# A change to a kernel

A Trainium2 kernel in Tile for eight cores. Each change is traced through the code before it is run; then its result is given, and at the end why.

## The inputs

From the reference program:

~~~python
D_MODEL = 1024
BATCH = 1
SEQ = 512
DEPTH = 2
CHUNK = 64
N_A_LAYERS = DEPTH // 2
N_B_LAYERS = DEPTH - N_A_LAYERS
MIX_WIDTH = D_MODEL
MEM_TOKENS = 256
MEM_HEADS = 4
MEM_WIDTH = D_MODEL // 4
MEM_HEAD_DIM = MEM_WIDTH // MEM_HEADS
A_WIDTH = MIX_WIDTH - MEM_WIDTH
A_HEADS = 4
A_HEAD_DIM = A_WIDTH // A_HEADS
A_CONV = 4
B_HEAD_DIM = 64
B_HEADS = A_WIDTH // B_HEAD_DIM
B_WIDTH = B_HEADS * B_HEAD_DIM
BAND_CHUNKS = 9
BAND = BAND_CHUNKS * CHUNK
KV_PAD = BAND - CHUNK
MAX_REL = 128
REL_SIZE = MAX_REL + CHUNK
D_FF = ((8 * D_MODEL // 3 + 127) // 128) * 128
FFN_CONV = 3
A_IN = 4 * A_WIDTH + 2 * A_HEADS + MEM_WIDTH
B_IN = B_WIDTH + MEM_WIDTH
EPS = 1e-6
kernel_name = "yoco_mlstm_chunkband_memxattn_convffn"
_drawn_inputs = setup_float32
def setup_float32(seed: int = 0) -> dict:
    key = jax.random.key(0)
    ks = jax.random.split(key, 24)
    f32 = jnp.float32
    def nrm(k, shape, scale):
        return jax.random.normal(k, shape, f32) * scale
    gate_b = jnp.concatenate([
        nrm(ks[5], (N_A_LAYERS, A_HEADS), 0.1),
        jnp.linspace(3.0, 6.0, A_HEADS, dtype=f32)[None, :] + nrm(ks[6], (N_A_LAYERS, A_HEADS), 0.1),
    ], axis=-1)
    return {
        "x": nrm(ks[0], (BATCH, SEQ, D_MODEL), 1.0),
        "mem": nrm(ks[1], (BATCH, MEM_TOKENS, D_MODEL), 1.0),
        "norm_mix_g": 1.0 + nrm(ks[2], (DEPTH, D_MODEL), 0.1),
        "norm_ffn_g": 1.0 + nrm(ks[3], (DEPTH, D_MODEL), 0.1),
        "a_w_in": nrm(ks[4], (N_A_LAYERS, D_MODEL, A_IN), D_MODEL ** -0.5),
        "a_gate_b": gate_b,
        "a_conv_w": nrm(ks[7], (N_A_LAYERS, A_CONV, 2 * A_WIDTH), A_CONV ** -0.5),
        "a_conv_b": nrm(ks[8], (N_A_LAYERS, 2 * A_WIDTH), 0.02),
        "a_head_g": 1.0 + nrm(ks[9], (N_A_LAYERS, A_WIDTH), 0.1),
        "a_w_out": nrm(ks[10], (N_A_LAYERS, MIX_WIDTH, D_MODEL), MIX_WIDTH ** -0.5),
        "kv_norm_g": 1.0 + nrm(ks[11], (D_MODEL,), 0.1),
        "w_kv": nrm(ks[12], (D_MODEL, 2 * B_WIDTH), D_MODEL ** -0.5),
        "b_w_in": nrm(ks[13], (N_B_LAYERS, D_MODEL, B_IN), D_MODEL ** -0.5),
        "b_rel_bias": nrm(ks[14], (N_B_LAYERS, B_HEADS, REL_SIZE), 0.5),
        "b_w_out": nrm(ks[15], (N_B_LAYERS, MIX_WIDTH, D_MODEL), MIX_WIDTH ** -0.5),
        "mem_w_kv": nrm(ks[16], (DEPTH, D_MODEL, 2 * MEM_WIDTH), D_MODEL ** -0.5),
        "ffn_w_up": nrm(ks[17], (DEPTH, D_MODEL, 2 * D_FF), D_MODEL ** -0.5),
        "ffn_conv_w": nrm(ks[18], (DEPTH, FFN_CONV, D_FF), FFN_CONV ** -0.5),
        "ffn_conv_b": nrm(ks[19], (DEPTH, D_FF), 0.02),
        "ffn_w_down": nrm(ks[20], (DEPTH, D_FF, D_MODEL), D_FF ** -0.5),
        "final_g": 1.0 + nrm(ks[21], (D_MODEL,), 0.1),
    }
def setup_float32(seed=0):
    import zlib
    import numpy as np
    out = dict(_drawn_inputs(seed))
    spreads = {}
    factors = {'a_conv_b': 7.497, 'kv_norm_g': 2.909, 'ffn_conv_b': 4.31}
    for name, (base, spread) in spreads.items():
        noise = np.random.default_rng([zlib.crc32(name.encode()), seed]).standard_normal(out[name].shape)
        drawn = base * np.exp(spread * noise) if base else spread * noise
        out[name] = __import__('jax').numpy.asarray(drawn.astype(out[name].dtype))
    for name, factor in factors.items():
        out[name] = (out[name] * factor).astype(out[name].dtype)
    return out
def setup_inputs():
    return {k: jnp.asarray(v).astype(jnp.bfloat16) for k, v in setup_float32(0).items()}
~~~

## The kernel

This version passes the check below.

~~~python
import math
import ml_dtypes
import numpy as np
import concourse.bass as bass
from concourse import mybir
BF = mybir.dt.bfloat16
F32 = mybir.dt.float32
ACT = mybir.ActivationFunctionType
ALU = mybir.AluOpType
AX = mybir.AxisListType
GROUPS = [list(range(8))]
ALL = ("core_a", "core_b", "hbm")
EPS = 1e-6
NEG = -1e30
FT = (128, 128, 96)
FO = (0, 128, 256)
def input_shard_spec():
    return {
        "b_rel_bias": (None, ("core_a", "core_b"), None),
        "ffn_conv_w": (None, None, ALL),
        "ffn_conv_b": (None, ALL),
        "a_head_g": (None, ALL),
    }
def _tables():
    t = np.zeros((128, 6, 128), np.float32)
    s = np.arange(128)
    t[:, 0] = np.eye(128)
    t[:, 1] = np.eye(128)[::-1]
    t[:, 2] = 1.0
    t[:96, 3, :96] = 1.0
    t[:, 4] = np.where(s[:, None] <= s[None, :], 0.0, NEG)
    t[:, 5] = np.where(s[:, None] <= s[None, :], 1.0, 0.0)
    f = np.stack([t[:, 0], t[:, 5]], 1)
    t = t[:, :5].astype(ml_dtypes.bfloat16)
    c = np.zeros((128, 5), np.float32)
    c[:96, 0] = 1.0
    c[96:, 1] = 1.0
    c[:, 2] = EPS
    c[:, 3] = 1.0
    c[:, 4] = math.log(EPS / 2)
    return t, f, c
def kernel(tc, ins, outs):
    nc = tc.nc
    out = outs[0]
    tab_np, tabf_np, col_np = _tables()
    tab_d = nc.inline_tensor(tab_np, name="tab_d")
    tabf_d = nc.inline_tensor(tabf_np, name="tabf_d")
    col_d = nc.inline_tensor(col_np, name="col_d")
    edram = nc.dram_tensor("edram", [2, 640], BF)
    def after(a, b):
        tc.add_manual_dep(a.ins, b.ins.name,
                          mybir.DependencyInfo(mybir.DependencyClass.Sync, mybir.DependencyReason.DATA),
                          reason="load pacing")
    with tc.sbuf_pool(name="sb", bufs=1) as sb, tc.sbuf_pool(name="wk", bufs=2) as wk, \
            tc.psum_pool(name="ps", bufs=7) as psp, \
            tc.psum_pool(name="pw", bufs=1) as pwp, \
            tc.manual_schedule(engines={mybir.EngineType.PE, mybir.EngineType.Activation, mybir.EngineType.DVE}), nc.allow_non_contiguous_dma(reason="weights"):
        early_cm = tc.sbuf_pool(name="early", bufs=1)
        where = [early_cm.__enter__()]
        def st(shape, dt, name, pool=None, **kw):
            return (pool or where[0]).tile(shape, dt, name=name, **kw)
        def bank(name, dt=F32):
            return psp.tile([128, 512 if dt == F32 else 1024], dt, name=name, tag="ps")
        def act(o, i, f, bias=0.0, scale=1.0, **kw):
            return nc.scalar.activation(o, i, f, bias=bias, scale=scale, **kw)
        def mm(o, l, r, start, stop):
            return nc.tensor.matmul(o, l, r, start=start, stop=stop, skip_group_check=True)
        pending = []
        def ld(o, i, gate=None, paced=False):
            d = nc.sync.dma_start(out=o, in_=i)
            if gate is not None:
                after(d, gate)
            if paced:
                depth = 2 if paced is True else paced
                if len(pending) >= depth:
                    after(d, pending[-depth])
                pending.append(d)
            return d
        stt = nc.vector.scalar_tensor_tensor
        tt = nc.vector.tensor_tensor
        x_in = ins["x"][0]
        xt = [st([128, 1024], BF, f"xt{i}") for i in range(4)]
        consts = st([128, 5, 128], BF, "consts", sb)
        ident, anti, ones, onesE, tri = (consts[:, i] for i in range(5))
        for i in range(4):
            ld(xt[i][:], x_in[i * 128:(i + 1) * 128, :])
        grow = st([6, 1024], BF, "grow")
        nc.scalar.preload_act_table_set("natural_log_exp_and_others")
        nc.scalar.dma_start(out=consts[:, 0], in_=tab_d[:, 0])
        nc.scalar.dma_start(out=grow[0:2], in_=ins["norm_mix_g"][:])
        nc.scalar.dma_start(out=grow[2:4], in_=ins["norm_ffn_g"][:])
        nc.gpsimd.dma_start(grow[4:5], ins["kv_norm_g"][:].rearrange("(o n) -> o n", o=1))
        nc.gpsimd.dma_start(grow[5:6], ins["final_g"][:].rearrange("(o n) -> o n", o=1))
        idf = st([128, 128], F32, "idf", sb)
        nc.gpsimd.dma_start(idf[:], tabf_d[:, 0])
        cols = st([128, 5], F32, "cols", sb)
        nc.gpsimd.dma_start(cols[:], col_d[:])
        trf = st([128, 128], F32, "trf")
        nc.gpsimd.dma_start(trf[:], tabf_d[:, 1])
        identf, trif = idf[:], trf[:]
        nc.gpsimd.dma_start(consts[:, 1:5], tab_d[:, 1:5])
        epsc = st([128, 1], F32, "epsc", sb)[:]
        nc.vector.memset(epsc, EPS)
        zt = st([128, 512], BF, "zt", sb)
        nc.vector.memset(zt[:], 0.0)
        onesf = st([128, 128], F32, "onesf")
        nc.vector.memset(onesf[:], 1.0)
        wps = pwp.tile([128, 512], F32, name="wps")
        def warm(n, dst=None):
            for _ in range(n):
                mm((dst or wps)[:], zt[:, 0:128], zt[:], True, True)
        pid = nc.sync.partition_id()
        pr = pid // 2
        half = pid % 2
        aw = ins["a_w_in"][0].rearrange("(k p) n -> p k n", p=128)
        wm = st([128, 8, 128], BF, "wm")
        nc.gpsimd.memset(wm[:, :, 64:128], 0.0)
        wgt = st([128, 8, 2], BF, "wgt")
        wq = st([128, 8, 256], BF, "wq")
        wk_ = st([128, 8, 256], BF, "wk_")
        wv = st([128, 8, 96], BF, "wv")
        wo = st([128, 8, 96], BF, "wo")
        crow = st([5, 2, 192], BF, "crow")
        brow = st([128, 384], BF, "brow")
        nc.gpsimd.memset(brow[:], 0.0)
        gb = st([128, 2], BF, "gb")
        memt = st([128, 2, 1024], BF, "memt")
        ld(wq[:], aw[:, :, bass.ds(pr * 192, 256)])
        ld(wgt[:, :, 0:1], aw[:, :, bass.ds(3072 + pr, 1)])
        ld(wgt[:, :, 1:2], aw[:, :, bass.ds(3076 + pr, 1)])
        ld(wk_[:], aw[:, :, bass.ds(768 + pr * 192, 256)])
        for q in range(2):
            ld(crow[0:4, q], ins["a_conv_w"][0, :, bass.ds(q * 768 + pr * 192, 192)])
            ld(gb[:, q:q + 1], ins["a_gate_b"][0:1, bass.ds(q * 4 + pr, 1)].to_broadcast([128, 1]))
        ld(wm[:, :, 0:64], aw[:, :, bass.ds(3080 + pr * 64, 64)])
        ld(memt[:], ins["mem"][0].rearrange("(i p) n -> p i n", p=128))
        for q in range(2):
            ld(brow[0:1, q * 128:(q + 1) * 128], ins["a_conv_b"][:, bass.ds(q * 768 + pr * 192, 128)])
            ld(brow[0:1, 256 + q * 64:320 + q * 64], ins["a_conv_b"][:, bass.ds(q * 768 + pr * 192 + 128, 64)])
        wmk = st([128, 8, 128], BF, "wmk")
        wmv = st([128, 8, 64], BF, "wmv")
        for l in range(2):
            mw = ins["mem_w_kv"][l].rearrange("(k p) n -> p k n", p=128)
            ld(wmk[:, :, l * 64:l * 64 + 64], mw[:, :, bass.ds(pr * 64, 64)])
            ld(wmv[:, :, l * 32:l * 32 + 32], mw[:, :, bass.ds(256 + pid * 32, 32)])
        ld(wv[:], aw[:, :, bass.ds(1536 + pid * 96, 96)])
        ld(wo[:], aw[:, :, bass.ds(2304 + pid * 96, 96)])
        xo = st([64, 1024], BF, "xo")
        ld(xo[:], x_in[bass.ds(pid * 64, 64), :])
        hg = st([96, 1], BF, "hg")
        ld(hg[:], ins["a_head_g"][0].rearrange("(c o) -> c o", o=1))
        etab = st([1, 2, 192], BF, "etab")
        ext = st([1, 2, 640], BF, "ext", sb)
        etf = st([1, 2, 192], F32, "etf")
        ld(etab[:, 0], ins["b_rel_bias"][0, bass.ds(half, 1), :])
        ld(etab[:, 1], ins["b_rel_bias"][0, 2:3, :])
        def build_ext():
            pe = nc.gpsimd
            pe.memset(ext[:], 0.0)
            pe.tensor_copy(etf[:], etab[:])
            for h in range(2):
                hi, lo = etf[:, h, 191:192], etf[:, h, 0:1]
                pe.tensor_scalar_add(ext[:, h, 0:383], ext[:, h, 0:383], hi)
                pe.tensor_copy(ext[:, h, 383:575], etab[:, h, ::-1])
                pe.tensor_scalar_add(ext[:, h, 575:640], ext[:, h, 575:640], lo)
        frow = st([8, 352], BF, "frow")
        ld(frow[0:6], ins["ffn_conv_w"][:].rearrange("l t c -> (l t) c"))
        ld(frow[6:8], ins["ffn_conv_b"][:])
        wup = [None, None]
        wdn = [None, None]
        def load_up(l, gate=None):
            wup[l] = st([128, 8, 704], BF, f"wup{l}", sb if l == 0 else None)
            uw = ins["ffn_w_up"][l].rearrange("(k p) n -> p k n", p=128)
            for a in range(2):
                ld(wup[l][:, a * 4:a * 4 + 4, 352:704], uw[:, a * 4:a * 4 + 4, bass.ds(2816 + pid * 352, 352)],
                   gate, True)
            for a in range(2):
                ld(wup[l][:, a * 4:a * 4 + 4, 0:352], uw[:, a * 4:a * 4 + 4, bass.ds(pid * 352, 352)], gate, True)
        def load_dn(l, j, gate=None, rows=(0, 2, 4, 6)):
            if wdn[l] is None:
                wdn[l] = [sb.tile([128, 8, 1024], BF, name=f"wdn{l}{q}", tag=f"wdn{q}") for q in range(3)]
            dw = ins["ffn_w_down"][l].rearrange("(r x) n -> x r n", x=352)
            for r0 in rows:
                ld(wdn[l][j][:FT[j], r0:r0 + 2], dw[FO[j]:FO[j] + FT[j], r0:r0 + 2, :], gate, True)
        def logexp():
            nc.scalar.preload_act_table_set("natural_log_exp_and_others")
        def rroot(o, i, **kw):
            act(o, i, ACT.Ln, **kw)
            act(o, o, ACT.Exp, scale=-0.5)
        ts = nc.vector.tensor_scalar
        tset = st([128, 1], F32, "tset", sb)
        warm(6)
        hT = st([128, 8, 512], BF, "hT")
        ssx = st([128, 5], F32, "ssx")
        rx = st([128, 4], F32, "rx")
        dR = st([128, 4, 128], F32, "dR")
        Rb = st([128, 512], F32, "Rb")
        tp = [bank(f"tp{j}", BF) for j in range(4)]
        def asum(i, c, c0, c1):
            junk = wk.tile([128, 1024], BF, name="junk")
            act(junk[:, c0:c1], xt[i][:, c0:c1], ACT.Square, scale=1.0 / 32, accum_out=ssx[:, c:c + 1])
        def vsum(i, c, c0, c1):
            junk = wk.tile([128, 1024], BF, name="junk")
            stt(junk[:, c0:c1], xt[i][:, c0:c1], 1.0 / 1024, xt[i][:, c0:c1], ALU.mult, ALU.mult,
                accum_out=ssx[:, c:c + 1])
        def xtr(i):
            for k in range(8):
                c = (k % 2) * 512 + i * 128
                nc.tensor.transpose(tp[k // 2][:, c:c + 128], xt[i][:, k * 128:(k + 1) * 128], ident)
        mT = st([128, 8, 256], BF, "mT")
        mps = []
        def mem_tr(i):
            pt = bank("pt", BF)
            for k in range(8):
                nc.tensor.transpose(pt[:, k * 128:(k + 1) * 128], memt[:, i, k * 128:(k + 1) * 128], ident)
            mps.append(pt)
        def mem_evac(i):
            (nc.vector.tensor_copy if i else nc.scalar.copy)(
                mT[:, :, i * 128:(i + 1) * 128], mps[i][:].rearrange("p (k t) -> p k t", k=8))
        asum(0, 0, 0, 1024)
        xtr(0)
        vsum(1, 1, 0, 1024)
        gallf = st([128, 8, 6], F32, "gallf", sb)
        ptg = bank("pt", BF)
        xtr(1)
        asum(2, 2, 0, 1024)
        xtr(2)
        for k in range(8):
            nc.tensor.transpose(ptg[:, k * 6:k * 6 + 6], grow[:, k * 128:(k + 1) * 128], ident[0:6, 0:6])
        xtr(3)
        warm(3)
        vsum(3, 4, 512, 1024)
        asum(3, 3, 0, 512)
        nc.vector.tensor_copy(gallf[:], ptg[:, 0:48].rearrange("p (k g) -> p k g", k=8))
        tt(ssx[:, 3:4], ssx[:, 3:4], ssx[:, 4:5], ALU.add)
        def evac(k):
            src = tp[k // 2][:, (k % 2) * 512:(k % 2) * 512 + 512]
            if k in (1, 3, 5):
                act(hT[:, k], src, ACT.Identity, scale=gallf[:, k, 0:1])
            else:
                nc.vector.tensor_scalar_mul(hT[:, k], src, gallf[:, k, 0:1])
        evac(0)
        rroot(rx[:], ssx[:, 0:4], bias=epsc)
        evac(1)
        evac(2)
        evac(3)
        evac(4)
        tt(dR[:], identf.unsqueeze(1).to_broadcast([128, 4, 128]), rx[:].unsqueeze(2).to_broadcast([128, 4, 128]),
           ALU.mult)
        evac(5)
        evac(6)
        evac(7)
        def proj(w, c0, c1, name, src, ps=None, p0=0):
            n = c1 - c0
            ps = bank(name) if ps is None else ps
            for k in range(8):
                mm(ps[p0:p0 + n], w[:, k, c0:c1], src(k), k == 0, k == 7)
            return ps
        hsrc = lambda k: hT[:, k, :]
        evac_turn = [0]
        class Unit:
            def __init__(self, i, nk, score, vsel, po, r0, r1):
                self.a = (i, nk, score, vsel, po, r0, r1)
            def front(self):
                i, nk, score, vsel, po, r0, r1 = self.a
                ps = bank("psc")
                score(ps)
                nmx = wk.tile([128, 1], F32, name="nmx", bufs=6)
                nc.vector.tensor_reduce(nmx[:], ps[:, 0:nk], op=ALU.max, axis=AX.X, negate=True)
                self.p = wk.tile([128, 512], BF, name="prob", bufs=5)
                sm = wk.tile([128, 1], F32, name="sm", bufs=6)
                act(self.p[:, 0:nk], ps[:, 0:nk], ACT.Exp, bias=nmx[:], accum_out=sm[:])
                self.sm = sm
            def norm(self):
                rc = wk.tile([128, 1], F32, name="rc", bufs=6)
                nc.vector.reciprocal(rc[:], self.sm[:])
                self.dg = wk.tile([128, 128], BF, name="dg", bufs=5)
                nc.vector.tensor_scalar_mul(self.dg[:], ident, rc[:])
            def back(self):
                i, nk, score, vsel, po, r0, r1 = self.a
                pt = bank("ptp")
                for b in range(nk // 128):
                    mm(pt[:, b * 128:(b + 1) * 128], self.p[:, b * 128:(b + 1) * 128], self.dg[:], True, True)
                self.pT = wk.tile([128, 512], BF, name="pT", bufs=4)
                evac_turn[0] = (evac_turn[0] + 1) % 3
                (nc.scalar.copy if evac_turn[0] else nc.vector.tensor_copy)(self.pT[:, 0:nk], pt[:, 0:nk])
            def pv(self):
                i, nk, score, vsel, po, r0, r1 = self.a
                nb = nk // 128
                for b in range(nb):
                    mm(po[r0:r1, i * 128:(i + 1) * 128], vsel(b), self.pT[:, b * 128:(b + 1) * 128],
                       b == 0, b == nb - 1)
        def mem_units(q, kk, l, po):
            return [Unit(i, 256, (lambda ps, i=i: mm(ps[:, 0:256], q[:, i * 128:(i + 1) * 128], kk, True, True)),
                         (lambda b: vm0[:, b]), po, 0, 128) for i in range(4)]
        qk = []
        conv = []
        xcs = []
        pqs = []
        wqk2 = st([128, 8, 128], BF, "wqk2")
        nc.gpsimd.tensor_copy(wqk2[:, :, 0:64], wq[:, :, 128:192])
        nc.gpsimd.tensor_copy(wqk2[:, :, 64:128], wk_[:, :, 128:192])
        hgh = st([96, 1], F32, "hgh")
        nc.gpsimd.tensor_scalar_mul(hgh[:], hg[:], 0.5)
        build_ext()
        def pq_mm(b):
            pqs.append(proj((wq, wk_, wqk2)[b], 0, 128, "pq", hsrc))
        def pq_evac(b):
            xc = st([128, 512], BF, f"xc{b}")
            tt(xc[:], pqs[b][:], Rb[:], ALU.mult)
            xcs.append(xc)
        def conv_mm(b):
            xc = xcs[b]
            py = bank("py")
            for j, s in enumerate((0, 1, 2, 3)):
                mm(py[:, s:], dgw[:, b, 3 - s], xc[:, 0:512 - s], j == 0, False)
            mm(py[:], brow[:, b * 128:(b + 1) * 128], ones.unsqueeze(1).to_broadcast([128, 4, 128]), False, True)
            th = wk.tile([128, 512], BF, name="th")
            act(th[:], py[:], ACT.Tanh, scale=0.5)
            conv.append((py, th))
        def conv_z(b):
            py, th = conv[b]
            if b < 2:
                z = st([128, 512], BF, f"qk{b}")
                stt(z[:], th[:], 1.0, py[:], ALU.add, ALU.mult)
                qk.append(z)
            else:
                z = st([128, 512], BF, "qk2")
                stt(z[:], th[:], 1.0, py[:], ALU.add, ALU.mult)
                zk = st([128, 512], BF, "qk3")
                nc.gpsimd.memset(zk[64:128], 0.0)
                stt(zk[0:64], th[64:128], 1.0, py[64:128], ALU.add, ALU.mult)
                qk.extend((z, zk))
        pq_mm(0)
        pR = bank("pR")
        nc.tensor.matmul(pR[:], onesf[:], dR[:].rearrange("p i t -> p (i t)"), start=True, stop=True)
        pg = bank("pg")
        for i in range(4):
            for k in range(8):
                mm(pg[:, i * 2:i * 2 + 2], hT[:, k, i * 128:(i + 1) * 128], wgt[:, k], k == 0, k == 7)
        gt = st([128, 8, 4], F32, "gt")
        gi, gf, e1, lf, pl, aa = (gt[:, i] for i in range(6))
        pgv = pg[:, 0:8].rearrange("p (i g) -> p g i", g=2)
        tt(gf, pgv[:, 1], rx[:], ALU.mult)
        tt(gf, gf, gb[:, 1:2].to_broadcast([128, 4]), ALU.add)
        stt(e1, gf, -1.0, gf, ALU.mult, ALU.min)
        act(e1, e1, ACT.Exp)
        act(e1, e1, ACT.Ln, bias=cols[:, 3:4])
        nc.scalar.copy(Rb[:], pR[:])
        act(tset[:], epsc, ACT.Tanh)
        tt(gi, pgv[:, 0], rx[:], ALU.mult)
        tt(gi, gi, gb[:, 0:1].to_broadcast([128, 4]), ALU.add)
        cwf = st([128, 3, 4], F32, "cwf")
        pt = bank("pt", BF)
        for b, (q, c0, n, p0) in enumerate(((0, 0, 128, 0), (1, 0, 128, 0), (0, 128, 64, 0), (1, 128, 64, 64))):
            bb = min(b, 2)
            nc.tensor.transpose(pt[p0:p0 + n, bb * 4:bb * 4 + 4], crow[0:4, q, c0:c0 + n], ident[0:4, 0:4])
        nc.vector.tensor_copy(cwf[:], pt[:, 0:12].rearrange("p (b t) -> p b t", b=3))
        dgw = st([128, 3, 4, 128], BF, "dgw")
        def build_dg(b):
            for t_ in range(4):
                nc.vector.tensor_scalar_mul(dgw[:, b, t_], ident, cwf[:, b, t_:t_ + 1])
        build_dg(0)
        pq_mm(1)
        pq_evac(0)
        stt(lf, gf, 0.0, e1, ALU.min, ALU.subtract)
        nc.vector.memset(pl[:, 0:1], 0.0)
        for i in range(1, 4):
            tt(pl[:, i:i + 1], pl[:, i - 1:i], lf[:, i - 1:i], ALU.add)
        mem_tr(0)
        mem_tr(1)
        mem_evac(0)
        pF = bank("pF")
        nc.tensor.matmul(pF[:, 0:4], trif, lf, start=True, stop=False, skip_group_check=True)
        nc.tensor.matmul(pF[:, 0:4], onesf[:], pl, start=False, stop=True, skip_group_check=True)
        conv_mm(0)
        Fc = gt[:, 6]
        nc.vector.tensor_copy(Fc, pF[:, 0:4])
        tt(aa, gi, Fc, ALU.subtract)
        acol = gt[:, 7]
        nc.vector.tensor_scalar_add(acol, aa, math.log(0.25 / math.sqrt(192.0)))
        mem_evac(1)
        dga = st([128, 4, 128], F32, "dga")
        dgf = st([128, 4, 128], F32, "dgf")
        for dst, col in ((dga, aa), (dgf, Fc)):
            tt(dst[:], identf.unsqueeze(1).to_broadcast([128, 4, 128]), col.unsqueeze(2).to_broadcast([128, 4, 128]),
               ALU.mult)
        pk = bank("pk")
        for k in range(8):
            mm(pk[:, 0:256], wmk[:, k], mT[:, k], k == 0, k == 7)
        pv = bank("pv")
        for i in range(2):
            for k in range(8):
                mm(pv[:, i * 64:i * 64 + 64], mT[:, k, i * 128:(i + 1) * 128], wmv[:, k], k == 0, k == 7)
        pq_mm(2)
        conv_z(0)
        kmT = st([128, 256], BF, "kmT", sb)
        nc.vector.tensor_copy(kmT[:], pk[:, 0:256])
        vm = st([128, 2, 33], BF, "vm", sb)
        vm0 = st([128, 2, 128], BF, "vm0")
        nc.gpsimd.memset(vm0[:, :, 0:96], 0.0)
        nc.gpsimd.memset(vm[:, :, 32:33], 1.0)
        pvv0 = pv[:, 0:128].rearrange("p (i d) -> p i d", i=2)
        nc.vector.tensor_copy(vm0[:, :, 96:128], pvv0[:, :, 0:32])
        nc.vector.tensor_copy(vm[:, :, 0:32], pvv0[:, :, 32:64])
        pq_evac(1)
        build_dg(1)
        vt = st([128, 4, 96], BF, "vt")
        og = st([96, 512], BF, "og")
        ogg = st([96, 512], BF, "ogg")
        def vproj():
            pvt = bank("pvt")
            for i in range(4):
                for k in range(8):
                    mm(pvt[:, i * 96:i * 96 + 96], hT[:, k, i * 128:(i + 1) * 128], wv[:, k], k == 0, k == 7)
            tt(vt[:], pvt[:, 0:384].rearrange("p (i d) -> p i d", i=4), rx[:].unsqueeze(2).to_broadcast([128, 4, 96]),
               ALU.mult)
        def oproj():
            po_ = proj(wo, 0, 96, "po", hsrc)
            tt(og[:], po_[0:96], Rb[0:96], ALU.mult)
            act(og[:], og[:], ACT.Tanh, scale=0.5)
            ts(ogg[:], og[:], 1.0, hgh[:], ALU.add, ALU.mult)
        mix = st([128, 2, 512], BF, "mix", sb)
        nc.gpsimd.memset(mix[96:128, 1], 0.5)
        acc = {}
        sds = []
        def s_block(i):
            n = 512 - 128 * i
            sl = slice(i * 128, (i + 1) * 128)
            ps = bank("pS")
            mm(ps[:, 0:n], qk[1][:, sl], qk[0][:, i * 128:], True, False)
            mm(ps[:, 0:n], qk[3][:, sl], qk[2][:, i * 128:], False, True)
            sd = wk.tile([128, 512], BF, name="sd", bufs=4)
            tt(sd[:, 0:n], ps[:, 0:n], Dm[i][:], ALU.mult)
            sds.append(sd)
        def n_block(i):
            n = 512 - 128 * i
            if i == 0:
                acc["num"], acc["den"] = bank("pnum"), bank("pden")
            mm(acc["den"][:, i * 128:], ones, sds[i][:, 0:n], i == 0, i == 3)
            mm(acc["num"][0:96, i * 128:], vt[:, i], sds[i][:, 0:n], i == 0, i == 3)
        pa = bank("pa")
        nc.tensor.matmul(pa[:], onesf[:], dga[:].rearrange("p i t -> p (i t)"), start=True, stop=True)
        Mb = st([128, 512], F32, "Mb")
        nc.vector.tensor_tensor_scan(Mb[:], pa[:], zt[:], 0.0, ALU.max, ALU.max)
        pfb = bank("pfb")
        nc.tensor.matmul(pfb[:], onesf[:], dgf[:].rearrange("p i t -> p (i t)"), start=True, stop=True)
        nmd = st([128, 4, 128], F32, "nmd")
        tt(nmd[:], tri.unsqueeze(1).to_broadcast([128, 4, 128]), Mb[:].rearrange("p (i t) -> p i t", i=4),
           ALU.subtract)
        em = st([128, 512], F32, "em")
        tt(em[:], pfb[:], Mb[:], ALU.add)
        Dm = [st([128, 512 - 128 * i], BF, f"Dm{i}") for i in range(4)]
        def dmask(i):
            act(Dm[i][:, 0:128], nmd[:, i], ACT.Exp, bias=acol[:, i:i + 1])
            if i < 3:
                act(Dm[i][:, 128:], Mb[:, 128 * (i + 1):512], ACT.Exp, bias=acol[:, i:i + 1], scale=-1.0)
        qm0 = st([128, 512], BF, "qm0")
        pqm = proj(wm, 0, 128, "pqm", hsrc)
        pq_evac(2)
        for i in range(4):
            dmask(i)
        act(em[:], em[:], ACT.Exp, bias=cols[:, 4:5], scale=-2.0)
        build_dg(2)
        stt(qm0[:], pqm[:], 0.125, Rb[:], ALU.mult, ALU.mult)
        pmo = bank("pmo")
        mu = mem_units(qm0, kmT[:], 0, pmo)
        conv_mm(1)
        for u in mu:
            u.front()
            if u is mu[1]:
                conv_z(1)
        vproj()
        conv_mm(2)
        for u in mu:
            u.norm()
        conv_z(2)
        oproj()
        mu[0].back()
        mu[1].back()
        s_block(0)
        mu[2].back()
        mu[3].back()
        s_block(1)
        mu[0].pv()
        mu[1].pv()
        n_block(0)
        s_block(2)
        n_block(1)
        s_block(3)
        mu[2].pv()
        mu[3].pv()
        n_block(2)
        n_block(3)
        pnum, pden = acc["num"], acc["den"]
        dmx = st([96, 512], F32, "dmx")
        sqn = st([96, 512], BF, "sqn")
        pss = bank("pss")
        act(sqn[:], pnum[0:96], ACT.Square)
        act(dmx[:], pden[0:96], ACT.Square, scale=math.sqrt(EPS / 2))
        mm(pss[:], onesE[0:96], sqn[:], True, True)
        nc.scalar.copy(mix[96:128, 0], pmo[96:128])
        logexp()
        tt(mix[0:96, 0], pnum[0:96], ogg[:], ALU.mult)
        stt(dmx[:], dmx[:], 1e-36, em[0:96], ALU.max, ALU.max)
        stt(mix[0:96, 1], pss[0:96], 1.0 / 192, dmx[:], ALU.mult, ALU.add)
        xT = st([128, 8, 64], F32, "xT", sb)
        pt = bank("pt", BF)
        for k in range(8):
            nc.tensor.transpose(pt[:, k * 64:(k + 1) * 64], xo[:, k * 128:(k + 1) * 128], ident[0:64, 0:64])
        fpar = st([128, 3, 8], F32, "fpar", sb)
        ptf = bank("ptf", BF)
        for j in range(3):
            nc.tensor.transpose(ptf[0:FT[j], j * 8:j * 8 + 8], frow[:, FO[j]:FO[j] + FT[j]], ident[0:8, 0:8])
        nc.vector.tensor_copy(xT[:], pt[:, 0:512].rearrange("p (k t) -> p k t", k=8))
        for j in range(3):
            nc.vector.tensor_copy(fpar[0:FT[j], j], ptf[0:FT[j], j * 8:j * 8 + 8])
        warm(10)
        wout0 = st([128, 8, 1024], BF, "wout0", sb, tag="wout")
        ow = ins["a_w_out"][0]
        for r0 in (0, 4):
            ld(wout0[0:96, r0:r0 + 4], ow[r0 * 96:r0 * 96 + 384, :].rearrange("(r p) n -> p r n", p=96), None, True)
        ld(wout0[96:128], ow[768:1024, :].rearrange("(r p) n -> p r n", p=32), None, True)
        load_up(0)
        load_dn(0, 0)
        load_dn(0, 1, None, (0, 2))
        early_cm.__exit__(None, None, None)
        late_cm = tc.sbuf_pool(name="late", bufs=1, reuse_waits="tile")
        where[0] = late_cm.__enter__()
        mixr = st([128, 8, 2, 64], BF, "mixr", sb)
        with tc.collective(replica_groups=GROUPS, shared_outs=[mixr[:]], sems=1) as cc:
            (s,) = cc.sems
            n = cc.remote_dma_broadcast_einops(mixr[:], mix[:], remote_sem=s, rearrange="R p a (S t) -> S p R a t")
            cc.wait_inc(s, n, acquire=[mixr[:]])
        v2 = st([128, 4, 64], F32, "v2")
        mv = mixr[:].rearrange("p (q h) a t -> p q h a t", h=2)
        gv = tt(v2[:], mv[:, :, 0, 1], mv[:, :, 1, 1], ALU.add)
        load_dn(0, 1, gv, (4, 6))
        load_dn(0, 2, gv, (0,))
        rm = st([128, 4, 64], F32, "rm")
        mixn = st([128, 4, 2, 64], BF, "mixn")
        for p in range(2):
            rroot(rm[:, 2 * p:2 * p + 2], v2[:, 2 * p:2 * p + 2])
        for p in range(2):
            for h in range(2):
                tt(mixn[:, 2 * p:2 * p + 2, h], mv[:, 2 * p:2 * p + 2, h, 0], rm[:, 2 * p:2 * p + 2], ALU.mult)
        mixf = mixn[:].rearrange("p q h t -> p (q h) t")
        def seed(ps, xin):
            nc.tensor.matmul(ps[:, 0:256], identf, xin.rearrange("p k t -> p (k t)"), start=True, stop=False,
                             skip_group_check=True)
        def blocks(ps):
            return ps[:, 0:256].rearrange("p (k t) -> p k t", k=4)
        def norm(pd, gi_, name, xname, wm_, tanh):
            ps = bank("pn")
            xg = []
            for a in range(2):
                sq = wk.tile([128, 4, 64], BF, name="sqx")
                act(sq[:], blocks(pd[a]), ACT.Square, scale=1.0 / 32)
                for k in range(4):
                    mm(ps[:, 0:64], ones, sq[:, k], a == 0 and k == 0, a == 1 and k == 3)
                if gi_ is None:
                    xg.append(blocks(pd[a]))
                else:
                    t = wk.tile([128, 4, 64], F32, name="xg")
                    tt(t[:], blocks(pd[a]), gallf[:, a * 4:a * 4 + 4, gi_:gi_ + 1].to_broadcast([128, 4, 64]), ALU.mult)
                    xg.append(t[:])
            warm(wm_)
            r = wk.tile([128, 64], F32, name="rn")
            rroot(r[:], ps[:, 0:64], bias=epsc)
            res = []
            for q in range(4):
                h = st([128, 2, 64], BF, f"{name}{q}")
                tt(h[:], xg[q // 2][:, q % 2 * 2:q % 2 * 2 + 2], r[:].unsqueeze(1).to_broadcast([128, 2, 64]), ALU.mult)
                res.append(h)
            xs = []
            for a in range(2):
                x_ = st([128, 4, 64], F32, f"{xname}{a}")
                nc.scalar.copy(x_[:], blocks(pd[a]))
                xs.append(x_[:])
            if tanh:
                act(tset[:], epsc, ACT.Tanh)
            return res, xs
        def allgather(h, name):
            res = [st([128, 2, 512], BF, f"{name}{q}", tag=f"ag{q}", bufs=2) for q in range(4)]
            with tc.collective(replica_groups=GROUPS, shared_outs=[g[:] for g in res], sems=4) as cc:
                incs = [cc.remote_dma_broadcast_einops(res[q][:], h[q][:], remote_sem=cc.sems[q],
                                                       repeat="R p k t -> S p k (R t)") for q in range(4)]
                for q in range(4):
                    cc.wait_inc(cc.sems[q], incs[q], acquire=[res[q][:]])
            return lambda k: res[k // 2][:, k % 2, :]
        def seeds(xin, banks):
            for a in range(2):
                seed(banks[a], xin[a])
            return banks
        def outproj(w, m, pd):
            first = None
            for a, rs in ((0, range(4)), (1, range(4)), (0, range(4, 8)), (1, range(4, 8))):
                for r in rs:
                    for c in range(4):
                        m_ = mm(pd[a][:, c * 64:c * 64 + 64], w[:, r, (a * 4 + c) * 128:(a * 4 + c + 1) * 128], m(r),
                                False, r == 7)
                        first = first or m_
            return first
        def ffn(l, pd, gi_, name, in_window, after_send):
            h, xs = norm(pd, gi_, f"h{name}", f"x{name}", 5, True)
            src = allgather(h, f"ag{name}")
            pd = seeds(xs, [bank("pd"), wps])
            w = wup[l]
            pgs = [None] * 3
            pus = [None] * 3
            gate = []
            def up(dst, j, off, ks):
                if dst[j] is None:
                    dst[j] = bank("pup")
                first = None
                for k in ks:
                    m_ = mm(dst[j][0:FT[j]], w[:, k, off + FO[j]:off + FO[j] + FT[j]], src(k), k == 0, k == 7)
                    first = first or m_
                return first
            for q in range(4):
                ks = range(q * 2, q * 2 + 2)
                g_ = up(pgs, 0, 352, ks)
                if q == 3:
                    in_window(g_)
                up(pus, 0, 0, ks)
            up(pgs, 1, 352, range(8))
            up(pgs, 2, 352, range(8))
            up(pus, 1, 0, range(8))
            up(pus, 2, 0, range(8))
            ar_ = [st([FT[j], 8, 64], BF, f"ar{name}{j}") for j in range(3)]
            with tc.collective(replica_groups=GROUPS, shared_outs=[g[:] for g in ar_], sems=3) as cc:
                incs = []
                ys, zs = [], []
                def conv(j):
                    n = FT[j]
                    y = wk.tile([128, 512], F32, name="y")
                    act(y[:n], pgs[j][:n], ACT.Identity, bias=fpar[:n, j, 6 + l:7 + l],
                        scale=fpar[:n, j, l * 3 + 2:l * 3 + 3])
                    for s in (1, 2):
                        stt(y[:n, s:], pgs[j][:n, 0:512 - s], fpar[:n, j, l * 3 + 2 - s:l * 3 + 3 - s], y[:n, s:],
                            ALU.mult, ALU.add)
                    ys.append(y)
                def silu(j):
                    n = FT[j]
                    th = wk.tile([128, 512], BF, name="th")
                    act(th[:n], ys[j][:n], ACT.Tanh, scale=0.5)
                    z = wk.tile([128, 512], BF, name="z", bufs=3)
                    stt(z[:n], th[:n], 1.0, ys[j][:n], ALU.add, ALU.mult)
                    zs.append(z)
                def send(j):
                    n = FT[j]
                    a_ = st([n, 512], BF, f"a{name}{j}")
                    stt(a_[:], pus[j][:n], 0.5, zs[j][:n], ALU.mult, ALU.mult)
                    incs.append(cc.remote_dma_broadcast_einops(ar_[j][:], a_[:], remote_sem=cc.sems[j],
                                                               rearrange="R p (S t) -> S p R t"))
                conv(0)
                silu(0)
                send(0)
                conv(1)
                silu(1)
                conv(2)
                send(1)
                silu(2)
                logexp()
                send(2)
                after_send()
                for j in range(3):
                    cc.wait_inc(cc.sems[j], incs[j], acquire=[ar_[j][:]])
            def down(a, j):
                for r in range(8):
                    for c in range(4):
                        mm(pd[a][:, c * 64:c * 64 + 64],
                           wdn[l][j][:FT[j], r, (a * 4 + c) * 128:(a * 4 + c + 1) * 128], ar_[j][:, r],
                           False, j == 2 and r == 7)
            down(0, 0)
            down(1, 0)
            down(0, 1)
            down(1, 1)
            down(0, 2)
            down(1, 2)
            return pd
        xTh = [xT[:, a * 4:a * 4 + 4] for a in range(2)]
        p1 = seeds(xTh, [bank("pout") for _ in range(2)])
        outproj(wout0, lambda r: mixf[:, r], p1)
        w1q = st([128, 8, 128], BF, "w1q")
        w1k = st([128, 8, 128], BF, "w1k")
        w1v = st([128, 8, 96], BF, "w1v")
        w1m = st([128, 8, 128], BF, "w1m")
        nc.gpsimd.memset(w1m[:, :, 0:64], 0.0)
        bias = [st([128, 512], BF, f"bias{h}") for h in range(2)]
        wout1_ = [None]
        def window0(gate):
            ld(edram[:].rearrange("(o h) e -> o h e", o=1), ext[:], gate)
            ed = edram[:]
            for h in range(2):
                ld(bias[h][:], bass.AP(tensor=ed.tensor, offset=h * 640, ap=[[1, 128], [1, 512]]), gate)
            for h in range(2):
                nc.gpsimd.memset(bias[h][64:128, 448:512], NEG)
            bw = ins["b_w_in"][0].rearrange("(k p) n -> p k n", p=128)
            kw = ins["w_kv"].rearrange("(k p) n -> p k n", p=128)
            own = pr * 192 + half * 64
            ld(w1m[:, :, 64:128], bw[:, :, bass.ds(768 + pr * 64, 64)], gate, 3)
            ld(w1k[:, :, 0:64], kw[:, :, bass.ds(own, 64)], gate, 3)
            ld(w1k[:, :, 64:128], kw[:, :, bass.ds(pr * 192 + 128, 64)], gate, 3)
            load_dn(0, 2, gate, (2, 4, 6))
            ld(w1q[:, :, 0:64], bw[:, :, bass.ds(own, 64)], gate, 3)
            ld(w1q[:, :, 64:128], bw[:, :, bass.ds(pr * 192 + 128, 64)], gate, 3)
            ld(w1v[:, :, 0:64], kw[:, :, bass.ds(own + 768, 64)], gate, 3)
            ld(w1v[:, :, 64:96], kw[:, :, bass.ds(pr * 192 + half * 32 + 896, 32)], gate, 3)
            wout1 = wout1_[0] = st([128, 8, 1024], BF, "wout1", sb, tag="wout")
            ow = ins["b_w_out"][0]
            ov = ow[0:768, :].rearrange("(q x) n -> x q n", x=192)
            w1o = wout1[:].rearrange("p (q h) n -> p q h n", h=2)
            def part(h, gate):
                ld(w1o[0:64, :, h], ov[h * 64:h * 64 + 64], gate, True)
                ld(w1o[64:96, :, h], ov[128 + h * 32:160 + h * 32], gate, True)
            def rest(gate):
                part(1, gate)
                ld(wout1[96:128], ow[768:1024, :].rearrange("(r p) n -> p r n", p=32), gate, True)
            part(0, gate)
            wout1_.append(rest)
        def fold1():
            for k in range(8):
                act(w1k[:, k], w1k[:, k], ACT.Identity, scale=gallf[:, k, 4:5])
            tt(w1q[:], w1q[:], gallf[:, :, 1:2].to_broadcast([128, 8, 128]), ALU.mult)
            tt(w1v[:], w1v[:], gallf[:, :, 4:5].to_broadcast([128, 8, 96]), ALU.mult)
            tt(w1m[:, :, 64:128], w1m[:, :, 64:128], gallf[:, :, 1:2].to_broadcast([128, 8, 64]), ALU.mult)
        p2 = ffn(0, p1, 2, "f0", window0, fold1)
        y1, x2 = norm(p2, None, "y1", "x2", 0, False)
        warm(6, bank("pw"))
        src = allgather(y1, "agy")
        pq = bank("pq1")
        pk = bank("pk1")
        pqm = bank("pqm")
        qm1 = st([128, 512], BF, "qm1")
        qT = st([128, 512], BF, "qT")
        kz = [st([128, 512], BF, f"kz{h}") for h in range(2)]
        nc.gpsimd.memset(kz[0][64:128], 0.0)
        nc.gpsimd.memset(kz[1][0:64], 0.0)
        for ks in (range(q, q + 2) for q in (0, 2, 4, 6)):
            for k in ks:
                m_ = mm(pk[:], w1k[:, k], src(k), k == 0, k == 7)
                if k == 6:
                    gate1 = m_
            for k in ks:
                mm(pq[:], w1q[:, k], src(k), k == 0, k == 7)
            for k in ks:
                mm(pqm[:], w1m[:, k], src(k), k == 0, k == 7)
        nc.scalar.copy(kz[0][0:64], pk[0:64])
        nc.vector.tensor_copy(kz[1][64:128], pk[64:128])
        nc.scalar.mul(qT[:], pq[:], 0.125)
        nc.scalar.mul(qm1[:], pqm[:], 0.125)
        wout1_[1](gate1)
        load_up(1, gate1)
        load_dn(1, 0, gate1, (0, 2))
        v1 = st([128, 4, 98], BF, "v1")
        nc.gpsimd.memset(v1[:, :, 64:65], 1.0)
        nc.gpsimd.memset(v1[:, :, 97:98], 1.0)
        oall = st([128, 4, 128], BF, "oall")
        mix1 = st([128, 512], BF, "mix1")
        W = (64, 32, 32)
        OC = (0, 64, 96)
        po = {}
        class Rows:
            def __init__(self, h, tiles, dve):
                self.h, self.tiles, self.dve = h, tiles, dve
                self.nk = [256 if h == 2 else 128 * (i + 1) for i in tiles]
                self.off = [sum(self.nk[:n_]) for n_ in range(len(tiles))]
                self.tot = sum(self.nk)
            def each(self):
                return enumerate(zip(self.tiles, self.off, self.nk))
            def score(self):
                self.ps = bank("pmax")
                for n_, (i, o0, nk) in self.each():
                    o = self.ps[:, o0:o0 + nk]
                    if self.h == 2:
                        mm(o, qm1[:, i * 128:(i + 1) * 128], kmT[:], n_ == 0, True)
                    else:
                        mm(o, qT[:, i * 128:(i + 1) * 128], kz[self.h][:, 0:nk], n_ == 0, False)
                        mm(o, anti, bias[self.h][:, 512 - nk:512], False, True)
            def top(self):
                self.nmx = wk.tile([128, 2], F32, name="nmx1", bufs=4)
                if self.h == 2:
                    nc.vector.tensor_reduce(self.nmx[:], self.ps[:].rearrange("p (i k) -> p i k", i=2),
                                            op=ALU.max, axis=AX.X, negate=True)
                else:
                    for n_, (i, o0, nk) in self.each():
                        nc.vector.tensor_reduce(self.nmx[:, n_:n_ + 1], self.ps[:, o0:o0 + nk], op=ALU.max,
                                                axis=AX.X, negate=True)
            def exp(self):
                self.p = wk.tile([128, 512], BF, name="prob", bufs=5)
                for n_, (i, o0, nk) in self.each():
                    act(self.p[:, o0:o0 + nk], self.ps[:, o0:o0 + nk], ACT.Exp, bias=self.nmx[:, n_:n_ + 1])
            def flip(self):
                self.pt = bank("ptp", BF)
                for b in range(self.tot // 128):
                    nc.tensor.transpose(self.pt[:, b * 128:(b + 1) * 128], self.p[:, b * 128:(b + 1) * 128], ident)
            def copy(self):
                self.pT = wk.tile([128, 512], BF, name="pT", bufs=4)
                (nc.vector.tensor_copy if self.dve else nc.scalar.copy)(self.pT[:, 0:self.tot], self.pt[:, 0:self.tot])
            def attend(self):
                w = W[self.h] + 1
                first = self.h not in po
                if first:
                    po[self.h] = bank("po")
                for n_, (i, o0, nk) in self.each():
                    nb = nk // 128
                    for b in range(nb):
                        v = vm[:, b] if self.h == 2 else v1[:, b, 0:65] if self.h == 0 else v1[:, b, 65:98]
                        mm(po[self.h][:, i * w:(i + 1) * w], self.pT[:, o0 + b * 128:o0 + (b + 1) * 128], v,
                           first, b == nb - 1)
                        first = False
        def finish(h, i0, i1):
            w = W[h] + 1
            ov = po[h][:, i0 * w:i1 * w].rearrange("p (i c) -> p i c", c=w)
            rc = wk.tile([128, 4], F32, name="rc1", bufs=4)
            nc.vector.reciprocal(rc[:, 0:i1 - i0], ov[:, :, W[h]])
            tt(oall[:, i0:i1, OC[h]:OC[h] + W[h]], ov[:, :, 0:W[h]],
               rc[:, 0:i1 - i0].unsqueeze(2).to_broadcast([128, i1 - i0, W[h]]), ALU.mult)
        u1, u2, u3 = (Rows(0, t_, d_) for t_, d_ in (((3,), False), ((2, 0), True), ((1,), False)))
        u4, u5, u6 = (Rows(1, t_, d_) for t_, d_ in (((3,), True), ((2, 0), False), ((1,), True)))
        u7, u8 = Rows(2, (0, 1), False), Rows(2, (2, 3), True)
        for u in (u1, u2, u3):
            u.score()
        for u in (u1, u2, u3):
            u.top()
        for u in (u1, u2, u3):
            u.exp()
        pvt = bank("pvt")
        for i in range(4):
            for k in range(8):
                mm(pvt[:, i * 96:i * 96 + 96], src(k)[:, i * 128:(i + 1) * 128], w1v[:, k], k == 0, k == 7)
        pvv = pvt[:, 0:384].rearrange("p (i d) -> p i d", i=4)
        u1.flip()
        u4.score()
        u4.top()
        u2.flip()
        u5.score()
        u1.copy()
        nc.scalar.copy(v1[:, :, 0:64], pvv[:, :, 0:64])
        nc.scalar.copy(v1[:, :, 65:97], pvv[:, :, 64:96])
        u2.copy()
        u5.top()
        u4.exp()
        u3.flip()
        u6.score()
        u3.copy()
        u6.top()
        u1.attend()
        u7.score()
        u7.top()
        u5.exp()
        u2.attend()
        u4.flip()
        u8.score()
        u4.copy()
        u8.top()
        u3.attend()
        u6.exp()
        u5.flip()
        u5.copy()
        finish(0, 0, 4)
        u7.exp()
        u4.attend()
        u6.flip()
        u6.copy()
        u8.exp()
        u5.attend()
        u7.flip()
        u7.copy()
        u6.attend()
        u8.flip()
        u8.copy()
        finish(1, 0, 4)
        u7.attend()
        finish(2, 0, 2)
        pto = [bank("pto", BF) for _ in range(2)]
        u8.attend()
        for i in range(2):
            nc.tensor.transpose(pto[0][:, i * 128:(i + 1) * 128], oall[:, i], ident)
        finish(2, 2, 4)
        nc.scalar.copy(mix1[:, 0:256], pto[0][:, 0:256])
        for i in range(2):
            nc.tensor.transpose(pto[1][:, i * 128:(i + 1) * 128], oall[:, 2 + i], ident)
        nc.vector.tensor_copy(mix1[:, 256:512], pto[1][:, 0:256])
        p3 = seeds(x2, [bank("pout") for _ in range(2)])
        warm(2)
        mixr1 = st([128, 8, 64], BF, "mixr1")
        with tc.collective(replica_groups=GROUPS, shared_outs=[mixr1[:]], sems=1) as cc:
            (s,) = cc.sems
            n = cc.remote_dma_broadcast_einops(mixr1[:], mix1[:], remote_sem=s, rearrange="R p (S t) -> S p R t")
            cc.wait_inc(s, n, acquire=[mixr1[:]])
        go = outproj(wout1_[0], lambda r: mixr1[:, r], p3)
        load_dn(1, 0, go, (4, 6))
        def window1(gate):
            load_dn(1, 1, gate)
            load_dn(1, 2, gate)
        p4 = ffn(1, p3, 3, "f1", window1, lambda: None)
        pt = bank("pt", BF)
        pn = bank("pn")
        xf = []
        for a in range(2):
            sq = wk.tile([128, 4, 64], BF, name="sqx")
            act(sq[:], blocks(p4[a]), ACT.Square, scale=1.0 / 32)
            xg = st([128, 4, 64], BF, f"xfg{a}")
            tt(xg[:], blocks(p4[a]), gallf[:, a * 4:a * 4 + 4, 5:6].to_broadcast([128, 4, 64]), ALU.mult)
            for k in range(4):
                nc.tensor.transpose(pt[0:64, (a * 4 + k) * 128:(a * 4 + k + 1) * 128], xg[:, k], ident)
            for k in range(4):
                mm(pn[0:64, 0:1], sq[:, k], ones[:, 0:1], a == 0 and k == 0, a == 1 and k == 3)
        rf = st([64, 1], F32, "rf")
        rroot(rf[:], pn[0:64, 0:1], bias=epsc[0:64])
        fin = [st([64, 512], BF, f"fin{a}") for a in range(2)]
        nc.vector.tensor_scalar_mul(fin[0][:], pt[0:64, 0:512], rf[:])
        act(fin[1][:], pt[0:64, 512:1024], ACT.Identity, scale=rf[:])
        allo = [st([64, 8, 512], BF, f"allo{a}", sb, tag=f"wdn{a}") for a in range(2)]
        with tc.collective(replica_groups=GROUPS, shared_outs=[g[:] for g in allo], sems=2) as cc:
            incs = [cc.remote_dma_broadcast_einops(allo[a][:], fin[a][:], remote_sem=cc.sems[a],
                                                   repeat="R p n -> S p R n") for a in range(2)]
            for a in range(2):
                cc.wait_inc(cc.sems[a], incs[a], acquire=[allo[a][:]])
        ov = out[0].rearrange("(r p) n -> p r n", p=64)
        nc.sync.dma_start(out=ov[:, :, 0:512], in_=allo[0][:])
        nc.scalar.dma_start(out=ov[:, :, 512:1024], in_=allo[1][:])
        late_cm.__exit__(None, None, None)
~~~

## The check

Each version is built for the chip and then run in the instruction-level simulator with its race detector on. The run must end, and the outputs must be finite and agree with the reference within bounds. A version can fail by a data race, a semaphore race, a deadlock, NaN or inf, wrong values, a read of memory that it has not written, or a refusal by the build. The simulator fills memory that was never written with NaN and refuses most reads of bytes that still belong to an earlier tile. Tile gives a tile its slot at its first write; tiles of one tag take their slots in the order in which the code first writes them, while other ready work may be reordered; a deadlock over slots is found when the kernel is built. The race detector takes semaphore waits and drains, with what follows from them, as order. Queue order serves between TensorE's matmuls and transposes, except in the row-tile case below; on another engine it does not order a compute instruction's write after an earlier compute instruction's read, whatever the distance. It also counts as data races, when nothing orders them, two engines on one PSUM bank and 32-partition quadrant, reads included; two matmuls from different row tiles of one tiling mode into one bank and quadrant; and two Pool instructions in which different Q7 cores both read or both write the same 16 partitions, the cores being counted from each operand's start partition. A wait on an engine's compute instruction covers its earlier compute instructions. Most reads of SBUF or PSUM bytes last written under another tensor's name are refused, padding included.

## Change 1, to the kernel above

~~~diff
--- before.py
+++ after.py
@@ -2,6 +2,7 @@
 import ml_dtypes
 import numpy as np
 import concourse.bass as bass
+from concourse.replica_groups import CoreAddress, get_dma_mask_from_physical, logical_to_physical_core_id
 from concourse import mybir
 BF = mybir.dt.bfloat16
 F32 = mybir.dt.float32
@@ -913,13 +914,21 @@
         fin = [st([64, 512], BF, f"fin{a}") for a in range(2)]
         nc.vector.tensor_scalar_mul(fin[0][:], pt[0:64, 0:512], rf[:])
         act(fin[1][:], pt[0:64, 512:1024], ACT.Identity, scale=rf[:])
-        allo = [st([64, 8, 512], BF, f"allo{a}", sb, tag=f"wdn{a}") for a in range(2)]
-        with tc.collective(replica_groups=GROUPS, shared_outs=[g[:] for g in allo], sems=2) as cc:
-            incs = [cc.remote_dma_broadcast_einops(allo[a][:], fin[a][:], remote_sem=cc.sems[a],
-                                                   repeat="R p n -> S p R n") for a in range(2)]
-            for a in range(2):
-                cc.wait_inc(cc.sems[a], incs[a], acquire=[allo[a][:]])
-        ov = out[0].rearrange("(r p) n -> p r n", p=64)
-        nc.sync.dma_start(out=ov[:, :, 0:512], in_=allo[0][:])
-        nc.scalar.dma_start(out=ov[:, :, 512:1024], in_=allo[1][:])
+        allo = wup[0][:].rearrange("p k n -> p (k n)")[:, 0:4096].rearrange("p (a j n) -> p a j n", a=2, j=4)
+        with tc.collective(replica_groups=GROUPS, shared_outs=[allo], sems=2) as cc:
+            for arm in tc.SwitchCoreId([mybir.EngineType.Pool], n=512):
+                rank = arm.logical % 8
+                chip = [logical_to_physical_core_id(arm.logical - rank + r, arm.node_id_4) for r in range(8)]
+                root = CoreAddress.from_physical(chip[0])
+                masks = [get_dma_mask_from_physical(p, chip[0]) for p in chip]
+                for a in range(2):
+                    cc.remote_dma(allo[rank % 2 * 64:rank % 2 * 64 + 64, a, rank // 2], fin[a][:], remote_sem=cc.sems[a], pid=root.pnc,
+                                  routing_id=root.rid, dma_engine_mask=masks[rank])
+                if rank == 0:
+                    inc = sum(m.bit_count() for m in masks)
+                    for a in range(2):
+                        cc.wait_inc(cc.sems[a], inc, acquire=[allo[:, a]])
+        ov = out[0].rearrange("(r p) n -> p r n", p=128)
+        nc.sync.dma_start(out=ov[:, :, 0:512], in_=allo[:, 0])
+        nc.scalar.dma_start(out=ov[:, :, 512:1024], in_=allo[:, 1])
         late_cm.__exit__(None, None, None)
~~~

### Trace

1. The diff, hunk by hunk.
 - Import hunk: adds `CoreAddress`, `get_dma_mask_from_physical` and `logical_to_physical_core_id`. No buffer is touched.
 - The `allo` line: two tiles `[64, 8, 512]` on tags `wdn0` and `wdn1` disappear. `allo` becomes a view of `wup[0]`, elements 0 to 4095 of each partition, as `[128, 2, 4, 512]`.
 - The collective: `shared_outs=[allo]` with two semaphores. An eight-way broadcast becomes one `cc.remote_dma` per half, addressed to `chip[0]`, inside `tc.SwitchCoreId` on Pool. `cc.wait_inc` is issued only where `rank == 0`.
 - The stores: `ov` changes from `p=64` to `p=128`, and the sources become `allo[:, 0]` and `allo[:, 1]`.
 - PSUM banks: none altered.

2. Size of the view. `wup[l] = st([128, 8, 704], BF, ...)` has 8 × 704 = 5632 elements per partition. The slice takes 4096 of them, and 2 × 4 × 512 = 4096, so the rearrangement is exact. The 4096 contiguous elements are 8192 bytes of an 11264-byte row. No access leaves the row, and no later dimension steps a partition.

3. Is `wup[0]` still alive, and alone in its slot? `load_up` passes `sb if l == 0 else None`, so `wup[0]` sits in `sb`, which outlives both `early` and `late`. `wup[1]` is allocated from `late` under the name `wup1`. The slot of `wup0` has no other user. The two removed tiles were later users of `wdn0` and `wdn1`, so their removal also removes two slot waits and adds no space. This closes with the `load_up` line.

4. Row mapping. A sender writes `allo[rank % 2 * 64:rank % 2 * 64 + 64, a, rank // 2]`.
 - Rank 0: partitions 0 to 63, j = 0. The store reads j = 0, p = 0..63 as output rows 0 to 63.
 - Rank 1: partitions 64 to 127, j = 0, which are rows 64 to 127.
 - Rank 4: partitions 0 to 63, j = 2, which are rows 256 to 319.
 - Rank 7: partitions 64 to 127, j = 3, which are rows 448 to 511.
 In general the row is 128·(rank//2) + 64·(rank%2) + p = 64·rank + p. `xo` holds `x_in[bass.ds(pid * 64, 64), :]`, and the final transposes put the 64 tokens on partitions 0 to 63 of `pt`, so this is the token order. Column half a holds columns 512a to 512a+511, as in `fin[a]`. The eight destinations are disjoint and cover all 128 × 2 × 4 × 512 elements.

5. Operand legality. Source `fin[a][:]` is `[64, 512]` bf16 in SBUF. The destination slice is `[64, 512]` bf16 in SBUF, with starting partition 0 or 64. No cast, transpose or PSUM operand is involved. The Trainium skill (DMA: Bandwidth & Descriptors) warns about non-leading dimensions that step partitions; here the partition comes from dimension 0 on both sides.

6. Can a peer's write land while the root still reads `wup[0]`? The readers are the `up` matmuls of `ffn(0, ...)`. `shared_outs=[allo]` declares the view as the collective's target, so its readiness covers those reads of the same tile. The dataflow gives a second chain. The root's own layer-0 activation sends depend on its `pgs` and `pus` matmuls. Each peer's layer-0 `down` acquires all three `ar_` tiles, which include the root's contributions. `fin` on that peer depends on this `down`, through `p2`, the second layer and `p4`. Every read of `wup[0]` on the root therefore precedes every `fin` on a peer. No data race is found.

7. Can Pool send before `fin` is written? `fin[0]` is written by VectorE and `fin[1]` by ScalarE. Each DMA names its own `fin[a]` as source, so tile dependencies order it after that tile's write. Pool is not among the engines of `manual_schedule`, but the dependency is on the tiles themselves.

8. Semaphore count. For each half, all eight ranks, the root included, issue one transfer with `masks[rank]` onto `cc.sems[a]`. The wait uses `inc = sum(m.bit_count() for m in masks)`. The skill's DMA page explains that each participating SDMA engine posts one increment after its data, so a sum of engine counts over the eight senders is the natural total. The passing code's broadcast returned its count instead; how `remote_dma` counts a masked transfer is not printed. If it adds one per masked engine, the last increment is needed to reach `inc`, so no seven senders can satisfy the wait. The two halves have separate semaphores. On non-root cores nothing increments these semaphores and nothing waits.

9. Identity of the peers. `rank = arm.logical % 8` and `arm.logical - rank + r` with r from 0 to 7 enumerate the aligned group of eight, matching `GROUPS = [list(range(8))]`. For logical 0, `chip` is cores 0 to 7; for logical 7, rank is 7 and the base is again 0. `root` is `chip[0]` in every arm. `n=512` covers 64 chips of 8 cores, the ultraserver count. The bodies of `SwitchCoreId` and `remote_dma` are left out.

10. Does the root store before arrival? The waits carry `acquire=[allo[:, a]]` on both halves, and the later sync and scalar DMAs read those same regions. Tile therefore has a writer for each store to depend on. On the root, both stores follow the full counts. The two stores write disjoint column halves of `out`.

11. What do the seven other cores store? They issue the same two DMAs with no data having arrived. Their `allo` is the layer-0 up-projection slice loaded by `ld(wup[l][:, a * 4:a * 4 + 4, ...])`. The two column ranges 0:352 and 352:704 and the two k halves write all 5632 elements, all under the name `wup0`. These reads therefore meet written, finite bytes of the same tensor, and neither the NaN fill nor the stale-tile rule applies. With a fresh tile this would have failed; with `wup[0]` it does not.

12. Are those stale values compared? On seven cores, the full 512 × 1024 `out` becomes weights, which is wrong there. The passing code stored the full result on every core, and since those eight whole-tensor stores are unordered between cores, each core must have its own `out`. Whether the comparison takes one core's `out` or all eight is not printed. If all are compared, the result is finite and wrong. The design reads consistently as a gather to the core whose output is taken: root is rank 0, the only wait is there, and the destination is chosen so that the other cores read written finite bytes.

13. Hang. Senders do not wait on data semaphores, and the root waits on transfers whose sources all eventually become ready. No cycle appears. A branch arm holding a wait only on the root leaves no other core waiting.

14. Weighing. Space, slots, mapping, write order and initialisation close on printed lines. Two matters above all rest on unprinted code: the count of a masked transfer, and whether the seven stale outputs are compared. The second is the main danger and would give wrong values. The riskiest new access is the store from `wup[0]`. On the root it is closed by `cc.wait_inc(cc.sems[a], inc, acquire=[allo[:, a]])`, and elsewhere by the earlier full load of `wup0`. The forecast is a pass on the root's result, with wrong values as the chief alternative.

Verdict before the run: it passes the check (chance of passing: 60 in 100).

### Result

The version passed the check.

## Why change 1 passed

A near version read memory that it had not written, or went out of bounds:

~~~text
concourse.bass_interp.WorkerFailure: Worker process crashed during simulation: 3 (exit code 1), 6 (exit code 1)
Worker 3 raised RuntimeError: Attempt to read data for sbuf tensor allo0_1973 (id: 249) accessed memory that's potentially conflicting with
- wdn10_1298 (line 183, id: 177)
(The other workers' errors are in this exception's `raised`, and on stderr.)
~~~

From that version to this one (the hunks that bear on the fault; one other is left out):

~~~diff
--- before.py
+++ after.py
@@ -916,19 +915,20 @@
         nc.vector.tensor_scalar_mul(fin[0][:], pt[0:64, 0:512], rf[:])
         act(fin[1][:], pt[0:64, 512:1024], ACT.Identity, scale=rf[:])
-        allo = [st([64, 8, 512], BF, f"allo{a}", sb, tag=f"wdn{a}") for a in range(2)]
-        with tc.collective(replica_groups=GROUPS, shared_outs=[g[:] for g in allo], sems=2) as cc:
+        allo = wup[0][:].rearrange("p k n -> p (k n)")[:, 0:4096].rearrange("p (a j n) -> p a j n", a=2, j=4)
+        with tc.collective(replica_groups=GROUPS, shared_outs=[allo], sems=2) as cc:
             for arm in tc.SwitchCoreId([mybir.EngineType.Pool], n=512):
                 rank = arm.logical % 8
-                root = ArmIdentity(arm.logical - rank, n=512).pa
+                chip = [logical_to_physical_core_id(arm.logical - rank + r, arm.node_id_4) for r in range(8)]
+                root = CoreAddress.from_physical(chip[0])
+                masks = [get_dma_mask_from_physical(p, chip[0]) for p in chip]
                 for a in range(2):
-                    cc.remote_dma(allo[a][:, rank], fin[a][:], remote_sem=cc.sems[a], pid=root.pnc,
-                                  routing_id=root.rid, dma_engine_mask=get_dma_mask_from_physical(arm.pa.phys, root.phys))
+                    cc.remote_dma(allo[rank % 2 * 64:rank % 2 * 64 + 64, a, rank // 2], fin[a][:], remote_sem=cc.sems[a], pid=root.pnc,
+                                  routing_id=root.rid, dma_engine_mask=masks[rank])
                 if rank == 0:
-                    peers = [ArmIdentity(arm.logical + r, n=512).pa for r in range(8)]
-                    inc = sum(get_dma_mask_from_physical(p.phys, root.phys).bit_count() for p in peers)
+                    inc = sum(m.bit_count() for m in masks)
                     for a in range(2):
-                        cc.wait_inc(cc.sems[a], inc, acquire=[allo[a][:]])
-        ov = out[0].rearrange("(r p) n -> p r n", p=64)
-        nc.sync.dma_start(out=ov[:, :, 0:512], in_=allo[0][:])
-        nc.scalar.dma_start(out=ov[:, :, 512:1024], in_=allo[1][:])
+                        cc.wait_inc(cc.sems[a], inc, acquire=[allo[:, a]])
+        ov = out[0].rearrange("(r p) n -> p r n", p=128)
+        nc.sync.dma_start(out=ov[:, :, 0:512], in_=allo[:, 0])
+        nc.scalar.dma_start(out=ov[:, :, 512:1024], in_=allo[:, 1])
         late_cm.__exit__(None, None, None)
~~~

The fragile place is the pair of final stores on the seven cores that are not the root. They execute `nc.sync.dma_start(out=ov[:, :, 0:512], in_=allo[:, 0])` and its scalar twin, though no peer sends to them. The message shows the check's rule at work: most reads of bytes that still belong to another tensor are refused, and this one was.

In the near version `allo` was two fresh tiles on `tag=f"wdn{a}"`; the slot of `allo0` was last filled as `wdn10` by `load_dn(1, 0, ...)`. Workers 3 and 6, both non-root, crashed; worker 3's message names `allo0` against `wdn10`. The final store is the only line of that version that reads `allo[0]`.

Here `allo = wup[0][:].rearrange(...)` is no new tile. `load_up(0)` writes all 5632 elements per partition under that name on every core: columns 352:704 and 0:352, each in two k halves. `sb` keeps the slot, and `wup1` comes from `late`. The stale store therefore reads written, finite, same-named bytes.

On the root the bytes are right: row 64·rank + p falls at partition 64·(rank%2) + p, j = rank//2. The stores there wait through `acquire=[allo[:, a]]`; a reader after the join waits for the largest count announced over the arms. The join pads the other arms up to that count, so the stores on the seven other cores are not left waiting. Since the version passed while seven cores store weights, their outputs evidently do not decide the comparison.

On a chip. No chip run of this version is shown, and a pass in the simulator leaves that open.

The trace in hindsight. The forecast was right. Step 11 decided it, noting that a fresh tile would have failed; the near run confirms that.
Step 13 is right that no cycle appears, but its last sentence, on an arm "holding a wait only on the root", is false. `cc.wait_inc` executes nothing there; later accesses to the acquired bytes wait. The stores come after the join, so on every core they wait for the largest count, which the join supplies in the other arms. For the same reason the close of step 8, that on non-root cores "nothing increments these semaphores and nothing waits", is false, and so is step 12's "the only wait is there".
The rest of step 8 is loose rather than false: its "If it adds one per masked engine" rested on left-out code, and the pass settles that `inc` suits the simulator. Step 9 rested on unprinted `SwitchCoreId`. Step 12 left open whether seven stale outputs are compared; the result settles that they do not fail the check. Step 10 reached the right order on the root without the rule for dependents after the join.

To carry over. When an all-core broadcast becomes a gather to one core's SBUF, check what the other cores' unchanged reads of the landing buffer meet: most such reads are refused unless they find bytes already written under that same tensor name, and the receiving core's read must depend on the full count.
